# A change to a kernel

A Trainium2 kernel in raw Bass. Each change is traced through the code before it is run; then its result is given, and at the end why.

## The inputs

From the reference program:

~~~python
D_MODEL = 1024
BATCH = 1
SEQ = 512
DEPTH = 2
DEC_BATCH = 8
DEC_SEQ = 8
PAST_LEN = 256
PAGE_SIZE = 128
SSD_HEADS = 6
SSD_HEAD_DIM = 64
SSD_INNER = SSD_HEADS * SSD_HEAD_DIM
SSD_GROUPS = 2
SSD_STATE = 128
SSD_CONV = 4
SSD_CONV_DIM = SSD_INNER + 2 * SSD_GROUPS * SSD_STATE
SSD_CHUNK = 64
GLA_HEADS = 4
GLA_HEAD_K = 32
GLA_HEAD_V = 64
GLA_DK = GLA_HEADS * GLA_HEAD_K
GLA_DV = GLA_HEADS * GLA_HEAD_V
GLA_GATE_RANK = 16
GLA_TAU = 16.0
GLA_CHUNK = 16
ATT_HEADS = 6
ATT_HEAD_DIM = 64
ATT_DIM = ATT_HEADS * ATT_HEAD_DIM
DILATION_PATTERNS = ((128, 1), (512, 4), (2048, 16))
ATT_MAX_WINDOW = 2048
ATT_KEYS = DILATION_PATTERNS[0][0] // DILATION_PATTERNS[0][1] + 1
ATT_Q_BLOCK = 64
D_MIX = SSD_INNER + GLA_DV + ATT_DIM
IN_SPLITS = (SSD_INNER, SSD_CONV_DIM, SSD_HEADS,
             GLA_DK, GLA_DK, GLA_DV, GLA_DV, GLA_GATE_RANK,
             ATT_DIM, ATT_DIM, ATT_DIM)
D_IN_PROJ = sum(IN_SPLITS)
D_FF = ((8 * D_MODEL // 3 + 127) // 128) * 128
~~~

The reference program's inputs, by name, type and shape:

~~~text
x_prompt: float32 [1, 512, 1024]
x_sample: float32 [8, 8, 1024]
c_prompt: float32 [1, 1024]
c_sample: float32 [8, 1024]
state_ssd: float32 [2, 8, 6, 64, 128]
state_ssd_conv: float32 [2, 8, 3, 896]
state_gla: float32 [2, 8, 4, 32, 64]
cache_attn_k: float32 [2, 8, 256, 6, 64]
cache_attn_v: float32 [2, 8, 256, 6, 64]
w_in: float32 [2, 1024, 3222]
w_out: float32 [2, 1024, 1024]
ssd_conv_w: float32 [2, 4, 896]
ssd_conv_b: float32 [2, 896]
ssd_dt_bias: float32 [2, 6]
ssd_a_log: float32 [2, 6]
ssd_d: float32 [2, 6]
ssd_norm_w: float32 [2, 384]
gla_w_gate: float32 [2, 16, 128]
gla_b_gate: float32 [2, 128]
gla_norm_w: float32 [2, 64]
norm_w: float32 [2, 3, 1024]
w_mod: float32 [2, 1024, 9216]
b_mod: float32 [2, 9216]
ffn1_w_in: float32 [2, 1024, 5632]
ffn1_w_out: float32 [2, 2816, 1024]
ffn2_w_in: float32 [2, 1024, 5632]
ffn2_w_out: float32 [2, 2816, 1024]
norm_f: float32 [1024]
~~~

## The kernel

This version passes the check below. Parts that the changes do not touch are left out, as marked.

~~~python
import math
from contextlib import ExitStack
import concourse.bass as bass
from concourse import mybir
F32 = mybir.dt.float32
F32R = mybir.dt.float32r
I32 = mybir.dt.int32
ALU = mybir.AluOpType
ACT = mybir.ActivationFunctionType
AX = mybir.AxisListType
D = 1024
DEPTH = 2
SEQ = 512
# ... lines 14 to 17 left out
P = 128
# ... lines 19 to 32 left out
AH, AD = 6, 64
AI = AH * AD
NJ = AH * AD // P
NCH = SEQ // P
NTT = NCH + 1
# ... lines 38 to 48 left out
IN_UNITS = [("gqk", O_GQ, 256), ("lr", O_LR, 128), ("gv", O_GV, 256),
            ("aqk", O_AQ, 256), ("aqk", O_AQ + 256, 256), ("aqk", O_AQ + 512, 256),
            ("av", O_AV, 192), ("av", O_AV + 192, 192),
# ... lines 52 to 64 left out
def projection_groups():
    out = []
    for u, (kind, c0, width) in enumerate(IN_UNITS):
        nth = sum(1 for k, _, _ in IN_UNITS[:u] if k == kind)
        if kind in ("av", "gv"):
# ... lines 70 to 88 left out
def program(nc, A, O):
    ctx = ExitStack()
    with ctx:
# ... lines 92 to 98 left out
        def sem(name):
            if name not in stage_sems:
                stage_sems[name] = stage_ctx.enter_context(nc.semaphore(name))
            return stage_sems[name]
        retired = []
        def end_stage():
            for scope, _ in retired:
                scope.close()
            retired[:] = [(stage_ctx.pop_all(), list(stage_sems.values()))]
# ... lines 108 to 130 left out
        PS = ctx.enter_context(nc.psum_tensor("PS", [P, 8, 512], F32))
# ... lines 132 to 198 left out
        def unit_kind(n):
# ... lines 200 to 205 left out
            half, r = divmod(m, HF + DT)
# ... lines 207 to 339 left out
        def next_hi(e, unit):
            n, high, _ = unit
            e.wait_ge(w_ready[n % 2], 32 * (n // 2 + 1))
            e.activation(high, wslot[:, n % 2, 0:high.shape[-1]], ACT.Copy).then_inc(w_hi, 1)
        def next_lo(e, unit):
            n, high, low = unit
# ... lines 346 to 610 left out
        def prompt(h):
            return slice(h * HALF, min(SEQ, (h + 1) * HALF))
# ... lines 613 to 641 left out
        def tail_dve(e, q, m, banks, first_done, second_done, opening, before=lambda: None):
# ... lines 643 to 674 left out
        def ffn_block(l, q, k, m_gate, n0, next_units, pending):
# ... lines 676 to 678 left out
            if True:
# ... lines 680 to 757 left out
                with nc.Block(no_gpsimd_drain=True) as block:
# ... lines 759 to 946 left out
                    def _(e):
# ... lines 948 to 971 left out
                        def unit(half, n, i, opening=False, middle=None, ending=None):
                            g = tile_of(half, n, i)
                            u, s = g - PLAIN, unit_set(half, n)
                            if not opening:
                                gate_b(half, n - 1, i)
                            e.wait_ge(s_ready, 4 * u + 4)
                            hi_rest(n, i)
                            copy(g, 1, s1, s, 1)
                            if not opening or half == 0:
                                high_act(g - 1, g - 1 - half * HF)
                            if middle is None:
                                hi_gate(n + 1, i, lambda: e.wait_ge(prod, 6 * u + 2))
                            copy(g, 2, s2, s, 3)
                            if middle:
                                middle()
                            copy(g, 3, s7, s + 1, 4)
                            if middle is None:
                                e.wait_ge(s_ready, 4 * u + 7)
                                hi_sums()
                            e.wait_ge(comb, 3 * u + 1)
                            e.activation(s1, s1, ACT.Silu).then_inc(gate_ready, 1)
# ... lines 993 to 1061 left out
                        for half in range(2):
# ... lines 1063 to 1065 left out
                            unit(half, a, 0, opening=True)
                            if half == 0 and early:
                                keep_rows(-2)
                            pairs(e, a + 1, b - 1, lambda n, i: unit(half, n, i))
                            unit(half, b - 1, 0, middle=lambda: down_hi(e, b))
# ... lines 1071 to 1095 left out
                    def _(e):
# ... lines 1097 to 1153 left out
                        def unit(half, n, i, opening=False, middle=None):
                            g = tile_of(half, n, i)
                            u, s = g - PLAIN, unit_set(half, n)
                            if not opening:
                                second_half(g - 1)
                            if middle is None:
                                weight_sums(half, n + 1, i)
                            lo_rest(n, i, groups_of(g, 2))
                            if not opening or half == 0:
                                low_act(g - 1, g - 1 - half * HF)
                            if middle is None:
                                lo_gate(n + 1, i, groups_of(g + 1, 1))
                                last_sum(half, n + 1, i)
                            combine(s1, s + 2, 1, g, 2, 1)
                            if middle:
                                middle()
                            combine(s7, s, 2, g, 5, 3)
                            if middle is None:
                                lo_sums(groups_of(g + 1, 2))
                            combine(s2, s + 1, 3, g, 6, 2)
                            first_half(g)
# ... lines 1175 to 1277 left out
                        for half in range(2):
# ... lines 1279 to 1281 left out
                            unit(half, a, 0, opening=True)
                            pairs(e, a + 1, b - 1, lambda n, i: unit(half, n, i))
                            unit(half, b - 1, 0, middle=lambda: down_lo(e, b))
# ... lines 1285 to 1332 left out
        for l in range(DEPTH):
# ... lines 1334 to 1354 left out
            att_in = gla_in.enter_context(ExitStack())
            akT, av = scoped(att_in, "att_in", [(NJ, T), (NTT, AI)])
            gla_in2 = gla_in.enter_context(ExitStack())
            glr, gv = scoped(gla_in2, "gla_in", [(1, T), (NTT, GDV)])
            gqT, gkT, glr = gqk[:, 0, :], gqk[:, 1, :], glr[:, 0, :]
            oT = gqk
            q = "mx_"
            groups = GROUPS
            NG = len(groups)
            NU_IN = len(IN_UNITS)
            on_act = [g[1] in ("gr", "zx") or n % 2 == 0 for n, g in enumerate(groups)]
            kept_by = [sem("proj_kept_act") if a else sem("proj_kept_dve") for a in on_act]
            kept_no = [sum(1 for m in range(n + 1) if on_act[m] == on_act[n]) for n in range(NG)]
            last_group = [max(n for n, g in enumerate(groups) if g[0] == u) for u in range(NU_IN)]
            scope = ExitStack()
            hH, hL = [own(scope, q + n, [P, DT * T + P - TS], F32R) for n in ("hH", "hL")]
            own(scope, q + "weights", [P, 4 * SLOT])
            wH, wL = in_w
            att_t = own(scope, "att_prompt", [P, 2 * SEQ + 2 * SEQ + 2 * NCH * P])
            Sn, Pr, PT = carve(att_t, [(2, SEQ), (2, SEQ), (2, NCH, P)])
            tmp_t = own(scope, q + "tmp", [P, 2 * T])
            (tmp,), ts = carve(tmp_t, [(2, T)]), Sn[:, 0, :]
            pending = (2, 5)
            def bank_of(n):
                return 4 if n == 2 else 2 * (n % 2)
            def ring(d, h):
                m = (DT * h + d) % 4
                return tmp_t[:, m * HALF:m * HALF + prompt(h).stop - prompt(h).start]
            def tile_of_h(x, d, h):
                return x[:, d * T + prompt(h).start:d * T + prompt(h).stop]
            def samples_of_h(x):
                return x[:, 0:DT * T].rearrange("p (d t) -> p d t", t=T)[:, :, SEQ:T]
# ... lines 1387 to 1392 stand in the diff
            G, eG, kE, S0, St, Ws = carve(U_t, [(1, T), (1, T), (1, T), (NB, GDV), (2, GDV), (GH, TS)])
            X, qx, qE = carve(att_t, [(2, T), (2, T), (1, T)])
            kx = tmp
            (kEm,) = carve(att_t, [(NB, P)])
            masked = qx[:, 0, 0:GDV]
            cv = tmp
            oroot = [rms[:], tmp[:, 0, :]]
            cin_rows = gv.rearrange("p c v -> p (c v)")[:, 0:CT * P]
            G, ga, gb, eG, qE, kE, wg = [v[:, 0, :] for v in (G, eG, kE, eG, qE, kE, wg)]
            LEVELS = [None, 0, 1, 6, 5, 4, 3, 2]
            NLEV = len(LEVELS)
            HC = P // 2
            LEV_QK = [0] + [1 + 2 * n for n in range(NLEV - 1)]
            def lev_width(n):
                return T if n == 0 or LEVELS[n] <= 2 else SEQ
            def first(v, k):
                return v.rearrange("p (b t) -> p b t", t=2 ** (k + 1))[:, :, 0:2 ** k]
            def second(v, k):
                return v.rearrange("p (b t) -> p b t", t=2 ** (k + 1))[:, :, 2 ** k:2 ** (k + 1)]
            def lev_columns(n, v):
                return first(v, 0) if n == 0 else second(v, LEVELS[n])
            group_of = {k: min(n for n, g in enumerate(groups) if g[1] == k) for k in ("gqk", "lr", "gv", "aqk", "gr")}
            GATE_AT = group_of["gv"]
            LEV_AT = group_of["aqk"] - 1
            STATE_AT = LEV_AT + NLEV + 1
            group_of_tile = {g[4] - NJ: n for n, g in enumerate(groups) if g[1] == "zx"}
            ATT_FROM = last_group[max(u for u, x in enumerate(IN_UNITS) if x[0] in ("aqk", "av"))] + 1
            CONV_ORDER = [g[4] - NJ for g in groups if g[1] == "zx" and g[4] >= NJ]
            CIN_AT = 6
            def conv_of(s):
                i, odd = divmod(s - CIN_AT - 2, 2)
                return i if not odd and 0 <= i < CT else None
            SILU_AT = {19: CONV_ORDER[:3], 21: CONV_ORDER[3:6], 23: CONV_ORDER[6:]}
            DENSE_LAG = 2
            NS = NU + 3
            def group_at(s):
                n, part = divmod(s - DENSE_LAG, 2)
                return (ATT_FROM + n, part) if n >= 0 and ATT_FROM + n < NG else (None, 0)
            with nc.Block(no_gpsimd_drain=True) as block:
                @block.sync
                def _(e):
# ... lines 1434 to 1441 left out
                    for n in range(u_in + 2, u_out + 2):
                        if n == u_in + 4:
                            clear_retired(e)
                        if n == u_in + 11:
# ... lines 1446 to 1455 left out
                            for t in range(NTT):
# ... lines 1457 to 1462 left out
                                e.dma_start(dst, av[0:P if t < NCH else TS, t, :]).then_inc(sem("v_stored"), 16)
# ... lines 1464 to 1477 left out
                def _(e):
# ... lines 1479 to 1512 left out
                    def level(n):
# ... lines 1514 to 1524 left out
                        for c in range(NCH):
                            for h in range(GH):
                                r = slice(h * GK, (h + 1) * GK)
# ... lines 1528 to 1530 left out
                        if lev_width(n) == T:
                            for h in range(GH):
                                r = slice(h * GK, (h + 1) * GK)
# ... lines 1534 to 1546 left out
                    def gla_chunk(c):
# ... lines 1548 to 1556 left out
                        for p2 in range(2):
                            e.matmul(PS[:, 4 + p2, c * P:(c + 1) * P], St[:, c % 2, p2 * P:(p2 + 1) * P],
                                     qE[:, c * P:(c + 1) * P], start=True, stop=False, skip_group_check=True)
                            for h2 in range(2):
                                h = 2 * p2 + h2
                                ins = intra(PS[h2 * GV:(h2 + 1) * GV, 4 + p2, c * P:(c + 1) * P], slice(0, P), c,
                                            W[:, h, c * P:(c + 1) * P], h)
                        ins.then_inc(sem("gla_o"), 1)
                    def gla_sample_out():
                        e.wait_ge(sem("s0_loaded"), 16 * GH)
                        e.wait_ge(sem("gla_masked"), NCH)
                        for p2 in range(2):
                            for b in range(NB):
                                e.matmul(PS[:, 6, p2 * TS + b * NI:p2 * TS + (b + 1) * NI], S0[:, b, p2 * P:(p2 + 1) * P],
                                         qE[:, SEQ + b * NI:SEQ + (b + 1) * NI], start=(p2 == 0 and b == 0), stop=False,
                                         skip_group_check=True)
                        for h in range(GH):
                            p2, h2 = divmod(h, 2)
                            ins = intra(PS[h2 * GV:(h2 + 1) * GV, 6, p2 * TS:(p2 + 1) * TS], slice(0, TS), NCH,
                                        Ws[0:TS, h, :], h)
                        ins.then_inc(sem("gla_o"), 1)
                    def gla_norm_sums():
                        for p2 in range(2):
                            e.wait_ge(sem("o_squares"), p2 + 1)
                            e.wait_ge(sem("masks_loaded"), 16)
                            for h in range(2):
                                ins = e.matmul(PS[:, 4 + 2 * p2 + h, 0:HALF], bd64[:], halves(oroot[p2])[:, h, :],
                                               start=True, stop=True)
                            ins.then_inc(sem("o_sumsq"), 1)
                    def turn_cin():
                        e.wait_ge(sem("cin_loaded"), 16)
                        for c in range(CT):
                            ins = e.transpose(PS[:, 7, c * NC3:(c + 1) * NC3], cin_rows[0:NC3, c * P:(c + 1) * P],
                                              ident[0:NC3, 0:NC3])
                        ins.then_inc(sem("cin_turned"), 1)
                        e.wait_ge(sem("cin_kept"), 1)
                    def gla_sample_state():
                        e.wait_ge(sem("kEm_ready"), 1)
                        e.wait_ge(sem("o_root"), 2)
                        for b in range(NB):
                            ins = e.matmul(PS[:, 4 + b // 2, (b % 2) * GDV:(b % 2 + 1) * GDV], kEm[0:TS, b, :],
# ... lines 1598 to 1611 stand in the diff
                        for s in range(i + 1):
# ... lines 1613 to 1629 stand in the diff
                            e.wait_ge(sem(q + "h_ready"), lows(kt, h))
                            for c in range(2):
                                ins = products(e, [PS[:, bank_of(c) + h, 0:HALF]], [x[:, kt, c * P:(c + 1) * P] for x in w],
                                               [x_parts(hH, hL, kt)[h]], kt == 0, kt == DT - 1)
                                if h == 1 and kt == DT - 1:
                                    ins.then_inc(group_done, 1)
                    def third_group(h):
                        w = [slot_view(x, u_in + 1).rearrange("p (k n) -> p k n", k=DT) for x in (wH, wL)]
                        for kt in range(DT):
                            ins = products(e, [PS[:, bank_of(2) + h, 0:HALF]], [x[:, kt, :] for x in w],
                                           [x_parts(hH, hL, kt)[h]], kt == 0, kt == DT - 1)
                        return ins
                    e.wait_ge(w_split, u_in + 1)
                    first_groups(0)
                    second_sums(e, q)
                    e.wait_ge(w_split, u_in + 2)
                    third_group(0)
                    first_groups(1)
                    third_group(1).then_inc(group_done, 1)
                    e.wait_ge(sem("pads_ready"), 2)
                    for n in range(ATT_FROM):
                        if n >= 3:
                            group(n)
                        if n == GATE_AT:
                            gate_in()
                        if 0 <= n - LEV_AT < NLEV:
                            level(n - LEV_AT)
                        if n == STATE_AT:
                            turn_ke()
                        if 0 <= n - STATE_AT - 1 < NCH:
                            gla_chunk(n - STATE_AT - 1)
                        if n == STATE_AT + 1 + NCH:
                            gla_sample_out()
                        if n == STATE_AT + 2 + NCH:
                            gla_norm_sums()
                        if n == ATT_FROM - 1:
                            gla_sample_state()
                    for s in range(NS):
                        n, part = group_at(s)
                        if n is not None:
                            group(n, part, 2)
                        if s == 0:
# ... lines 1672 to 1683 stand in the diff
                    e.wait_ge(group_done, groups_after(u_in - 1) + n + 1)
                    def move(dst, src, f=None, scale=1.0):
                        if on_scalar:
                            return e.activation(dst, src, ACT.Copy if f is None else f, scale=scale)
                        if scale != 1.0:
                            return e.tensor_scalar(dst, src, scale, None, ALU.mult)
                        return e.tensor_copy(dst, src)
                    nt = P if c < NCH else TS
                    if kind == "aqk":
                        ins = move(halves((aqT if m < NJ else akT)[:, m % NJ, :]), bank2(b))
                    elif kind == "gqk":
                        if m == 0:
                            ins = move(halves(gqT), bank2(b), scale=GK ** -0.5)
                        else:
                            ins = move(halves(gkT), bank2(b))
                    elif kind == "lr":
                        move(halves(glr[0:RANK, :]), PS[0:RANK, b:b + 2, 0:HALF])
                        ins = move(halves(glr[DT_AT:DT_AT + SH, :]), PS[DT_AT:DT_AT + SH, b:b + 2, 0:HALF])
                    elif kind == "gr":
                        ins = move(halves(grT[:, m, :]), bank2(b), ACT.Silu)
                    elif kind in ("av", "gv"):
                        width = IN_UNITS[u][2]
                        dst = av[0:nt, c, m * width:(m + 1) * width] if kind == "av" else gv[0:nt, c, :]
                        ins = move(dst, PS[0:nt, b, 0:width])
                    elif m < 3:
                        ins = move(halves(zT[:, m, :]), bank2(b), ACT.Silu)
                    else:
                        t = m - 3
                        e.wait_ge(sem("gla_stored"), 16 * 2 * GH)
                        move(U[:, t, CONV - 1:CONV - 1 + HALF], PS[:, b, 0:HALF])
                        move(U[:, t, CONV - 1 + HALF:CONV - 1 + SEQ], PS[:, b + 1, 0:SEQ - HALF])
                        ins = move(Us[:, t, :, CONV - 1:],
                                   PS[:, b + 1, SEQ - HALF:HALF].rearrange("p (b i) -> p b i", i=NI))
                    ins.then_inc(kept_by[n], 1)
                @block.scalar
                def _(e):
                    def high(d, h):
                        e.wait_ge(sem(q + "t_ready"), DT * h + d + 1)
                        e.activation(tile_of_h(hH, d, h), ring(d, h), ACT.Identity, bias=mod_col(3, d))\
                            .then_inc(sem(q + "h_hi"), 1)
                    for d in range(DT):
                        high(d, 0)
                    second_root(e, q)
                    high(0, 1)
                    e.wait_ge(sem(q + "h_sample"), 1)
                    e.activation(samples_of_h(hH), ts.rearrange("p (d t) -> p d t", d=DT), ACT.Copy)\
                        .then_inc(sem(q + "h_hi_samples"), 1)
# ... lines 1731 to 1744 stand in the diff
                            .then_inc(sem("o_kept"), 1)
                    def lev_exp(n):
                        w = lev_width(n)
                        e.wait_ge(sem("lev_dist"), n)
                        e.activation(X[:, n % 2, 0:w], X[:, n % 2, 0:w], ACT.Exp).then_inc(sem("lev_exp"), 1)
                    def after_group(n):
                        if on_act[n]:
                            keep(e, n, True)
                        if n in last_group and groups[n][0] + 2 < NU_IN:
                            split_hi(e, wH, u_in + groups[n][0] + 2)
                    for n in range(ATT_FROM):
                        after_group(n)
                        if n == GATE_AT:
                            e.wait_ge(sem("gate_abs"), 1)
                            e.activation(ga, ga, ACT.Exp, scale=-1.0).then_inc(sem("gate_exp"), 1)
                            e.wait_ge(sem("dt_kept"), 4)
                            e.activation(dt_abs, dt_abs, ACT.Exp, scale=-1.0).then_inc(sem("dt_exp"), 1)
                            e.wait_ge(sem("ssd_params"), 16 * 3)
                            e.activation(alog6, alog6, ACT.Exp).then_inc(sem("dt_ln"), 1)
                            e.wait_ge(sem("gate_exp"), 1)
                            e.activation(ga, ga, ACT.Ln, bias=ones[:, 0:1]).then_inc(sem("gate_ln"), 1)
                            e.wait_ge(sem("dt_one"), 1)
                            e.activation(dt_ln, dt_one, ACT.Ln).then_inc(sem("dt_ln"), 1)
                        if n == GATE_AT + 2:
                            e.wait_ge(sem("g_sum"), 1)
                            e.activation(eG, G, ACT.Exp).then_inc(sem("eG_ready"), 1)
                            e.wait_ge(sem("g_end"), 2)
                            e.activation(kE, gb, ACT.Exp, scale=-1.0).then_inc(sem("kE_exp"), 1)
                            lev_exp(1)
                        if n == GATE_AT + 3:
                            lev_exp(2)
                        if 0 <= n - LEV_AT < NLEV - 3:
# ... lines 1777 to 1786 left out
                                .then_inc(sem("oT_kept"), 1)
                            e.wait_ge(sem("oT_kept"), 2)
                            for p2 in range(2):
                                e.activation(oroot[p2], oT[:, p2, :], ACT.Square).then_inc(sem("o_squares"), 1)
                        if n == STATE_AT + 2 + NCH:
                            for p2 in range(2):
                                e.wait_ge(sem("o_sumsq"), p2 + 1)
                                e.activation(halves(oroot[p2]), bank2(4 + 2 * p2), ACT.Sqrt, scale=1.0 / GV, bias=epsc[:])\
                                    .then_inc(sem("o_root"), 1)
                    def first_tap(i):
                        t = CONV_ORDER[i]
                        w0, cb = convw[:, t:t + 1], cols[:, R_CONVB + t:R_CONVB + t + 1]
                        n = group_of_tile[t]
                        e.wait_ge(kept_by[n], kept_no[n])
                        if i == 0:
                            e.wait_ge(sem("u_pads"), 1)
                            e.wait_ge(sem("cin_kept"), 1)
                            e.wait_ge(sem("o_scaled"), 2)
                        if i >= 2:
                            e.wait_ge(sem("conv_done"), i - 1)
                        e.activation(cv[:, i % 2, 0:SEQ], U[:, t, 0:SEQ], ACT.Identity, scale=w0, bias=cb)\
                            .then_inc(sem("conv_first"), 1)
                        e.activation(cv[:, i % 2, SEQ:T].rearrange("p (b i) -> p b i", i=NI), Us[:, t, :, 0:NI],
                                     ACT.Identity, scale=w0, bias=cb).then_inc(sem("conv_first"), 1)
                    for s in range(NS):
                        if 1 <= s <= NU:
                            exps(s - 1)
                        n, part = group_at(s)
                        if part:
                            after_group(n)
                        if conv_of(s) is not None:
                            first_tap(conv_of(s))
# ... lines 1819 to 1825 stand in the diff
                    link = Link(e, q + "norm_step")
                    s3 = ts.rearrange("p (d t) -> p d t", d=DT)
                    s4 = ts.rearrange("p (d b i) -> p d b i", d=DT, i=NI)
                    def scale_half(d, h):
                        if DT * h + d >= 4:
                            e.wait_ge(sem(q + "h_ready"), lows((d - 4) % DT, h if d >= 4 else 0))
                        scale_x(e, 1, d, h, ring(d, h)).then_inc(sem(q + "t_ready"), 1)
                    def low(d, h):
                        e.wait_ge(sem(q + "h_hi"), DT * h + d + 1)
                        shift_low(e, 1, d, tile_of_h(hL, d, h), ring(d, h), tile_of_h(hH, d, h))\
                            .then_inc(sem(q + "h_ready"), 1)
                    scale_half(0, 0)
                    for d in range(1, DT):
                        scale_half(d, 0)
                        low(d - 1, 0)
                    low(DT - 1, 0)
                    finish_x(e, q, pending, small[:, 512:512 + TS])
                    sample_scale(e, link, 1, s4)
                    second_inverse(e, q)
                    scale_half(0, 1)
                    sample_rms(e, link, s3)
                    sample_shift(e, 1, s4).then_inc(sem(q + "h_sample"), 1)
                    scale_half(1, 1)
                    e.wait_ge(sem(q + "h_hi_samples"), 1)
                    e.tensor_tensor(samples_of_h(hL), s3, samples_of_h(hH).bitcast(F32), ALU.subtract)\
                        .then_inc(sem(q + "h_ready"), 1)
                    low(0, 1)
                    for d in range(2, DT):
                        scale_half(d, 1)
                        low(d - 1, 1)
                    low(DT - 1, 1)
# ... lines 1857 to 1863 stand in the diff
                        e.scalar_tensor_tensor(out=Sn[:, u % 2, 0:w], in0=PS[:, 4 + u % 2, 0:w], scalar=-scale,
                                               in1=nwin[:, SEQ - w:SEQ], op0=ALU.mult, op1=ALU.add)\
                            .then_inc(sem("neg_scores"), 1)
# ... lines 1867 to 1879 stand in the diff
                        e.tensor_copy(PT[:, u % 2, 0:i + 1, :],
                                      PS[:, 6, 0:(i + 1) * P].rearrange("p (s t) -> p s t", t=P))\
                            .then_inc(sem("pt_kept"), 1)
                    gla = Link(e, "gla_step")
                    def gates():
                        e.wait_ge(sem("gate_in"), 1)
                        e.tensor_scalar(halves(G), bank2(4), cols[:, R_BGATE:R_BGATE + 1], None, ALU.add)\
                            .then_inc(sem("gate_biased"), 1)
                        e.wait_ge(sem("gate_biased"), 1)
                        absolute(e, ga, G).then_inc(sem("gate_abs"), 1)
                        gla(e.tensor_scalar(gb, G, 0.0, None, ALU.min))
                    dt = Link(e, "dt_step")
                    by_head = lambda x: x.rearrange("p (c h) -> p c h", h=SH)
                    def dt_in():
                        e.wait_ge(sem("ssd_params"), 16 * 3)
                        e.wait_ge(sem("dt_zero"), 1)
                        e.wait_ge(sem("dt_turned"), 1)
                        n = NCH * SH
                        e.tensor_tensor(by_head(dt_x[:, 0:n]), by_head(PS[:, 6, 0:n]), bc(bias6, 1, NCH), ALU.add)\
                            .then_inc(sem("dt_kept"), 1)
                        e.tensor_tensor(dt_x[0:TS, n:], PS[0:TS, 6, n:n + SH], bias6[0:TS], ALU.add)\
                            .then_inc(sem("dt_kept"), 1)
                        e.wait_ge(sem("dt_kept"), 2)
                        absolute(e, dt_abs, dt_x).then_inc(sem("dt_kept"), 1)
                        e.tensor_scalar(dt_pos, dt_x, 0.0, None, ALU.max).then_inc(sem("dt_kept"), 1)
                        e.wait_ge(sem("dt_exp"), 1)
                        e.tensor_scalar(dt_one, dt_abs, 1.0, None, ALU.add).then_inc(sem("dt_one"), 1)
                    def dt_out():
                        for h2 in range(2):
                            r = slice(h2 * 64, (h2 + 1) * 64)
                            e.tensor_copy(dcol[r, :], d6[r, h2:SH:2])
                        e.tensor_tensor(batch4, bsel[:, 0:NB // 2], bsel[:, NB // 2:], ALU.add)
# ... lines 1912 to 1922 left out
                    def gla_norm(p2):
                        e.wait_ge(sem("o_root"), p2 + 1)
                        gla(e.reciprocal(oroot[p2], oroot[p2]))
                        e.tensor_tensor(oT[:, p2, :], oT[:, p2, :], oroot[p2], ALU.mult).then_inc(sem("o_scaled"), 1)
# ... lines 1927 to 2046 left out
                            for h in range(GH):
                                lev_keep(v, h)
                            if v == 0:
                                e.wait_ge(sem("kE_exp"), 1)
                                e.tensor_tensor(kE, kE, gkT, ALU.mult).then_inc(sem("kE_ready"), 1)
                                e.wait_ge(sem("eG_ready"), 1)
                                e.tensor_tensor(qE, eG, gqT, ALU.mult).then_inc(sem("kE_ready"), 1)
                        if n == STATE_AT:
                            e.wait_ge(sem("kEt_kept"), 2)
                            e.tensor_tensor(kEm[0:TS], bc(kEt[0:TS, NCH, :], 1, NB), bc(bsel[:], 2, P), ALU.mult)\
                                .then_inc(sem("kEm_ready"), 1)
                            e.wait_ge(sem("gla_zero"), 2)
                        if 0 <= n - STATE_AT - 1 < NCH:
                            gla_state(n - STATE_AT - 1)
                        if n == STATE_AT + 2 + NCH:
                            dt_out()
                        if n == STATE_AT + 1 + NCH:
                            e.wait_ge(sem("gla_o"), NCH + 1)
                            e.tensor_tensor(S0[:], S0[:], bc(eG[:, SEQ + NI - 1:T:NI], 2, GDV), ALU.mult)\
                                .then_inc(sem("gla_new"), 1)
                        if n == ATT_FROM - 1:
                            e.wait_ge(sem("gla_new"), 1)
                            e.wait_ge(sem("gla_new_local"), 1)
                            flat = S0.rearrange("p b v -> p (b v)")
                            e.tensor_tensor(flat, PS[:, 4:8, :].rearrange("p b n -> p (b n)"), flat, ALU.add)\
                                .then_inc(sem("gla_new"), 1)
                    for s in range(NS):
                        if 1 <= s <= NU:
                            normalize(s - 1)
                        n, part = group_at(s)
                        if part:
# ... lines 2078 to 2093 stand in the diff
            gla_in2.close()
            end_stage()
            scope = ExitStack()
            ring, qbd, KT, Sd, PTd, ktok, rows = scoped(
                scope, "dec", [(4, 2, AI), (NJ, 2, P), (2, NJ, PAST), (NJ, PAST + TS), (NJ, 5 * P), (2, AI), (1, CT * P)])
            (h0T, xdt, Bt, Gm, E_, EC, cbm, xdE, xdEs, ST, Btm, aexp, yb) = scoped(
                scope, "ssd", [(2, SI), (2, SI), (2, SG * SN), (2, SH * P), (2, SH, P), (2, SH, P), (SG, P),
                               (1, SI), (1, SI), (2, SI), (NB // 2, SG * SN), (SH, SP_), (2 * NJ, P)])
            h0n, stT = scoped(scope, "ssd_out", [(NB, NJ, P), (NJ, P)])
            rows, xdE, xdEs = rows[:, 0, :], xdE[:, 0, :], xdEs[:, 0, :]
            def key_rows(t):
                return ktok[:, t, :] if t < 2 else h0n[:, t - 2].rearrange("p j n -> p (j n)")
            nmaxd, rsumd = small[:, 2 * NU:2 * NU + NJ], small[:, 2 * NU + NJ:2 * NU + 2 * NJ]
            R3 = SH // SG
            PSf = PS.rearrange("p b n -> p (b n)")
            dec_scores, new_scores = PSf[:, 0:NJ * PAST], PSf[:, NJ * PAST:NJ * (PAST + TS)]
            ring_loaded = [sem(f"ring_loaded{i}") for i in range(4)]
            ORD = [0, 1, 2, NCH, 3]
            NP_ = len(ORD)
            NK = 2 * NP_
            KEYS_AT = [(0, 1), (2, 3), (4, 5), (6, 7)]
            NKB = len(KEYS_AT)
            VALUES_AT = {NK - 3: (0, 2, 4, 6), NK - 2: (1, 3, 5, 7)}
            V_ORDER = [b for k in sorted(VALUES_AT) for b in VALUES_AT[k]]
            PNEW = 4 * P
            def masked_p(j, m, s):
                at = (2 * m + s) * P
                return PTd[:, j, at:at + P]
            NEW_BANKS = (2, 3, 0)
            ssd_stored = sem("ssd_stored")
            def prompts_before(p):
                return sum(1 for c in ORD[:p] if c < NCH)
            def tok(c):
                return (slice(c * P, (c + 1) * P), P) if c < NCH else (slice(SEQ, T), TS)
            with nc.Block(no_gpsimd_drain=True) as block:
# ... lines 2129 to 2174 left out
                def _(e):
# ... lines 2176 to 2183 left out
                    def segments(k):
                        p, g = divmod(k, 2)
# ... lines 2186 to 2206 left out
                    def outputs(p):
# ... lines 2208 to 2219 left out
                        for h in range(SH):
                            j, h2 = divmod(h, 2)
# ... lines 2222 to 2245 left out
                    def old_state_out(p, b):
                        e.wait_ge(sem("h0T_kept"), b + 1)
                        for h in range(SH):
                            j, h2 = divmod(h, 2)
# ... lines 2250 to 2254 left out
                    def new_states(half):
# ... lines 2256 to 2261 left out
                        r = slice(32 * half, 32 * half + 32)
                        for h in range(SH):
                            j, h2 = divmod(h, 2)
# ... lines 2265 to 2296 left out
                    def scores(b):
                        if b == 0:
                            e.wait_ge(sem("ktok_kept"), NTT)
                            e.wait_ge(sem("qbd_ready"), 4)
                        e.wait_ge(sem("ky_kept"), b + 1)
                        r = slice(32 * (b // 2), 32 * (b // 2) + 32)
                        for j in range(NJ):
                            ins = e.matmul(dec_scores[r, j * PAST:(j + 1) * PAST], qbd[:, j, b % 2, r], KT[:, b % 2, j, :],
                                           start=(b % 2 == 0 and j % 2 == 0), stop=(b % 2 == 1), skip_group_check=True)
                        ins.then_inc(sem("k_used"), 1)
# ... lines 2307 to 2318 left out
                    def values_of_new():
                        e.wait_ge(sem("dec_pt_kept"), NJ)
                        for j in range(NJ):
                            e.matmul(PS[:, 1, j * P:(j + 1) * P], PTd[0:TS, j, PNEW:PNEW + P],
                                     av[0:TS, NCH, j * P:(j + 1) * P], start=(j == 0), stop=False, skip_group_check=True)
                    def values(bs):
                        first = V_ORDER.index(bs[0])
                        for i in range(4):
                            e.wait_ge(ring_loaded[i], 16 * (2 + first // 4 + 1))
                        for j in range(NJ):
                            for s in range(2):
                                for i, b in enumerate(bs):
                                    r = slice(32 * (b // 2), 32 * (b // 2) + 32)
                                    ins = e.matmul(PS[r, 1, j * P:(j + 1) * P], masked_p(j, b % 2, s)[:, r],
                                                   ring[:, i, s, j * P:(j + 1) * P], start=False,
                                                   stop=(first == 4 and s == 1), skip_group_check=True)
                        ins.then_inc(sem("v_used"), 1)
# ... lines 2336 to 2346 left out
                    for k in range(NK):
                        p, g = divmod(k, 2)
                        if k == NKB + 1:
                            segments(k + 1)
                        for b in KEYS_AT[k] if k < NKB else ():
                            turn_keys(b)
                            if b >= 1:
                                scores(b - 1)
                            if g == 1 and b == KEYS_AT[k][0]:
                                segments(k + 1)
                        if k == NKB:
                            scores(NB - 1)
# ... lines 2359 to 2361 left out
                        if k in VALUES_AT:
                            values(VALUES_AT[k])
# ... lines 2364 to 2407 left out
                def _(e):
                    def exps(k):
                        p, g = divmod(k, 2)
                        c = ORD[p]
                        _, n = tok(c)
                        hs = slice(g * R3, (g + 1) * R3)
# ... lines 2414 to 2442 left out
                    for k in range(NK):
                        p, g = divmod(k, 2)
# ... lines 2445 to 2469 left out
                    for h2 in range(2):
                        r = slice(h2 * AD, (h2 + 1) * AD)
# ... lines 2472 to 2488 left out
                def _(e):
# ... lines 2490 to 2508 left out
                    def causal(k):
                        p, g = divmod(k, 2)
# ... lines 2511 to 2517 left out
                    def parts(k):
                        p, g = divmod(k, 2)
                        c = ORD[p]
                        s, n = tok(c)
                        hs = slice(g * R3, (g + 1) * R3)
                        half = slice(g * R3 * SP_, (g + 1) * R3 * SP_)
# ... lines 2524 to 2571 left out
                    def new_state(b):
                        half, q = divmod(b, NB // 2)
# ... lines 2574 to 2582 left out
                    for h2 in range(2):
                        for m in range(2):
                            r = slice(h2 * AD, (h2 + 1) * AD)
# ... lines 2586 to 2593 left out
                    for k in range(NK):
                        p, g = divmod(k, 2)
# ... lines 2596 to 2821 left out
_OUTS = [("y_p", (1, SEQ, D)), ("y_s", (NB, NI, D)),
# ... lines 2823 to 2825 left out
         ("k_p", (DEPTH, 1, SEQ, AH, AD)), ("k_s", (DEPTH, NB, NI, AH, AD)),
         ("v_p", (DEPTH, 1, SEQ, AH, AD)), ("v_s", (DEPTH, NB, NI, AH, AD))]
# ... lines 2828 to 2833 left out
    arrays, ins, outs = {}, {}, {}
# ... lines 2835 to 2837 left out
        ins[name] = nc.dram_tensor(f"in_{name}", a.shape, _mybir.dt.from_np(a.dtype), kind="ExternalInput").ap()
# ... lines 2839 to 2843 left out
~~~

## The check

Each version is built for the chip and then run in the instruction-level simulator with its race detector on. The run must end, and the outputs must be finite and agree with the reference within bounds. A version can fail by a data race, a semaphore race, a deadlock, NaN or inf, wrong values, a read of memory that it has not written, or a refusal by the build. The simulator fills memory that was never written with NaN and refuses most reads of bytes that still belong to an earlier tile.

## Change 1, to the kernel above

~~~diff
--- before.py
+++ after.py
@@ -1387,6 +1387,8 @@
             def lows(d, h):
                 return d + 1 if h == 0 else DT + 1 + d + 1
             NU = AH * NCH
+            def unit(u):
+                return 2 * (u // (2 * NCH)) + u % 2, u // 2 % NCH
             scale = AD ** -0.5
             nmax, rsum = small[:, 0:NU], small[:, NU:2 * NU]
             W, kEt, wg = carve(mix_t, [(GH, SEQ), (NTT, P), (1, P)])
@@ -1598,14 +1600,14 @@
                                            gv[0:TS, NCH, :], start=True, stop=True)
                         ins.then_inc(sem("gla_new_local"), 1)
                     def scores(u):
-                        h, i = divmod(u, NCH)
+                        h, i = unit(u)
                         r = slice((h % 2) * AD, (h % 2 + 1) * AD)
                         if u >= 2:
-                            e.wait_ge(sem("neg_scores"), u - 1)
+                            e.wait_ge(sem("neg_scores"), u if u % 2 == 0 else u - 1)
                         e.matmul(PS[:, 4 + u % 2, 0:(i + 1) * P], aqT[r, h // 2, i * P:(i + 1) * P],
                                  akT[r, h // 2, 0:(i + 1) * P], start=True, stop=True).then_inc(sem("scored"), 1)
                     def turn(u):
-                        i = u % NCH
+                        _, i = unit(u)
                         e.wait_ge(sem("p_ready"), u + 1)
                         if u >= 1:
                             e.wait_ge(sem("pt_kept"), u)
@@ -1613,17 +1615,18 @@
                             ins = e.transpose(PS[:, 6, s * P:(s + 1) * P], Pr[:, u % 2, s * P:(s + 1) * P], ident[:])
                         ins.then_inc(sem("pt_turned"), 1)
                     def values(u):
-                        h, i = divmod(u, NCH)
-                        r = slice((h % 2) * AD, (h % 2 + 1) * AD)
-                        e.wait_ge(sem("pt_kept"), u + 1)
-                        if u >= 1:
+                        _, i = unit(u)
+                        e.wait_ge(sem("pt_kept"), u + 2)
+                        if u >= 2:
                             e.wait_ge(sem("o_kept"), u)
-                        if u == CIN_AT - 3:
+                        if u == CIN_AT - 4:
                             turn_cin()
                         for s in range(i + 1):
-                            ins = e.matmul(PS[r, 7, 0:P], av[:, s, h * AD:(h + 1) * AD], PT[:, u % 2, s, :],
-                                           start=(s == 0), stop=(s == i))
-                        ins.then_inc(sem("o_done"), 1)
+                            for v in (u, u + 1):
+                                h, _ = unit(v)
+                                ins = e.matmul(PS[(h % 2) * AD:(h % 2 + 1) * AD, 7, 0:P], av[:, s, h * AD:(h + 1) * AD],
+                                               PT[:, v % 2, s, :], start=(s == 0), stop=(s == i))
+                        ins.then_inc(sem("o_done"), 2)
                     def first_groups(h):
                         w = [slot_view(x, u_in).rearrange("p (k n) -> p k n", k=DT) for x in (wH, wL)]
                         for kt in range(DT):
@@ -1672,12 +1675,13 @@
                             for m in range(ATT_FROM - 2, ATT_FROM):
                                 e.wait_ge(kept_by[m], kept_no[m])
                             e.wait_ge(sem("gla_new"), 2)
-                        if s < NU:
+                        if s < NU and s % 2 == 0:
                             scores(s)
+                            scores(s + 1)
+                        if 0 <= s - 4 < NU and s % 2 == 0:
+                            values(s - 4)
                         if 0 <= s - 2 < NU:
                             turn(s - 2)
-                        if 0 <= s - 3 < NU:
-                            values(s - 3)
                 def keep(e, n, on_scalar):
                     u, kind, form, c, m = groups[n]
                     b = bank_of(n)
@@ -1731,14 +1735,14 @@
                     for d in range(1, DT):
                         high(d, 1)
                     def exps(u):
-                        w = (u % NCH + 1) * P
+                        w = (unit(u)[1] + 1) * P
                         e.wait_ge(sem("neg_max"), u + 1)
                         if u >= 2:
                             e.wait_ge(sem("pt_turned"), u - 1)
                         e.activation(Pr[:, u % 2, 0:w], Sn[:, u % 2, 0:w], ACT.Exp, scale=-1.0, bias=nmax[:, u:u + 1],
                                      accum_out=rsum[:, u:u + 1]).then_inc(sem("exps_done"), 1)
                     def o_copy(u):
-                        h, i = divmod(u, NCH)
+                        h, i = unit(u)
                         r = slice((h % 2) * AD, (h % 2 + 1) * AD)
                         e.wait_ge(sem("o_done"), u + 1)
                         e.activation(aqT[r, h // 2, i * P:(i + 1) * P], PS[r, 7, 0:P], ACT.Copy)\
@@ -1819,7 +1823,8 @@
                         for t in SILU_AT.get(s, ()):
                             e.wait_ge(sem("conv_done"), CONV_ORDER.index(t) + 1)
                             e.activation(xc[:, t, :], xc[:, t, :], ACT.Silu)
-                        if 0 <= s - 3 < NU:
+                        if 0 <= s - 4 < NU and s % 2 == 0:
+                            o_copy(s - 4)
                             o_copy(s - 3)
                 @block.vector
                 def _(e):
@@ -1857,7 +1862,7 @@
                     e.wait_ge(sem("masks_loaded"), 16)
                     link = Link(e, "att_step")
                     def negate(u):
-                        w = (u % NCH + 1) * P
+                        w = (unit(u)[1] + 1) * P
                         e.wait_ge(sem("scored"), u + 1)
                         if u >= 2:
                             e.wait_ge(sem("exps_done"), u - 1)
@@ -1867,13 +1872,13 @@
                         e.wait_ge(sem("neg_scores"), u + 1)
                         e.tensor_reduce(nmax[:, u:u + 1], Sn[:, u % 2, 0:w], AX.X, ALU.min).then_inc(sem("neg_max"), 1)
                     def normalize(u):
-                        w = (u % NCH + 1) * P
+                        w = (unit(u)[1] + 1) * P
                         e.wait_ge(sem("exps_done"), u + 1)
                         link(e.reciprocal(rsum[:, u:u + 1], rsum[:, u:u + 1]))
                         e.tensor_scalar(Pr[:, u % 2, 0:w], Pr[:, u % 2, 0:w], rsum[:, u:u + 1], None, ALU.mult)\
                             .then_inc(sem("p_ready"), 1)
                     def keep_pt(u):
-                        i = u % NCH
+                        _, i = unit(u)
                         e.wait_ge(sem("pt_turned"), u + 1)
                         if u >= 2:
                             e.wait_ge(sem("o_done"), u - 1)
@@ -2078,16 +2083,16 @@
                             after_group(n)
                         if s < NU:
                             negate(s)
-                        if 0 <= s - 2 < NU:
-                            keep_pt(s - 2)
-                        if s in (1, 4):
-                            gla_norm(s // 4)
                         if s == CIN_AT:
                             e.wait_ge(sem("gla_stored"), 16 * 2 * GH)
                             e.wait_ge(sem("cin_turned"), 1)
                             e.tensor_copy(Us[:, :, :, 0:CONV - 1],
                                           PS[:, 7, 0:CT * NC3].rearrange("p (c b r) -> p c b r", c=CT, b=NB))\
                                 .then_inc(sem("cin_kept"), 1)
+                        if 0 <= s - 2 < NU:
+                            keep_pt(s - 2)
+                        if s in (1, 4):
+                            gla_norm(s // 4)
                         if conv_of(s) is not None:
                             taps(conv_of(s))
             scope.close()
~~~

### Trace

**Step 1. The hunks in order.**
- `unit(u)` is new and maps a unit to (head, query chunk).
- PE `scores`: new index and new `neg_scores` wait; banks 4 and 5.
- PE `turn`: index only; bank 6.
- PE `values`: does a pair of units in bank 7, new `pt_kept` and `o_kept` waits, `turn_cin` at `u == CIN_AT - 4`, `o_done` +2.
- PE loop: scores in pairs, values before turn, lag 4 on even steps.
- ACT: `exps` width, `o_copy` index, two copies on even steps.
- DVE: widths in `negate`, `normalize`, `keep_pt`; the cin copy moves ahead of `keep_pt`.

**Step 2. The mapping.** AH = 6 and NCH = 4, so NU = 24. `2 * (u // 8) + u % 2, u // 2 % 4` gives u=0 (0,0), u=1 (1,0), u=2 (0,1), u=7 (1,3), u=8 (2,0), u=23 (5,3). All 24 pairs appear once. Widths are (i+1)*128, at most 512 fp32, one bank. The name `unit` also occurs in `ffn_block`, but as functions local to its engine bodies, and as a parameter of `next_hi`. No printed line rebinds it in `program`. Hidden lines cannot be judged.

**Step 3. Can scores overwrite a bank not yet read?** Step 2 runs `scores(2)` with `neg_scores >= 2`, so units 0 and 1 are both read. `scores(3)` waits 2 and needs `negate(1)`, whose count is 2. At step 22, `scores(22)` waits 22 and `scores(23)` waits 22; bank 5 last held unit 21, count 22. At step 0 neither waits, but `gla_new >= 2` precedes both and covers banks 4:8. The two matmuls use rows 0-63 and 64-127, different row tiles, and write banks 4 and 5. The same-bank row-tile hazard that the Trainium skill gives under PSUM collisions is therefore absent.

**Step 4. Pr and Sn slots.** `negate(u)` still waits for `exps_done >= u - 1`, so exps(u-2) has read Sn. `exps(u)` waits `pt_turned >= u - 1`, so turn(u-2) has read Pr. `turn(u)` waits `pt_kept >= u`, so bank 6 is free. Units are still handled in numeric order, so these counts hold.

**Step 5. Does `keep_pt` overwrite PT before both matmul sets read it?** `o_done` takes values 0, 2, 4, ... `keep_pt(2)` rewrites slot 0 and waits for 1, which only the pair (0,1) at 2 meets. `keep_pt(3)` rewrites slot 1 and waits for 2. `keep_pt(4)` waits for 3, met at 4 by pair (2,3). `keep_pt(23)` waits for 22, met by pair (20,21). Slot 1's previous user was 21. An increment of 2 lands whole, on the last matmul, and the skill's TensorE page says matmuls complete in program order, so it also covers the even head's matmul.

**Step 6. Is +2 legal on a compute instruction?** The general page says compute semaphores increment by 1, as opposed to 16 for DMA. Whether that is a refusal for 2 is not stated by the Trainium skill. The visible code does not use another. This remains a small risk.

**Step 7. Bank 7 with two open groups.** For pair (2,3), i=1: s=0 starts partitions 0-63, then starts 64-127; s=1 accumulates each and stops each. The outputs are 64 partitions, quadrants 0-1 and 2-3. "PSUM — Partial Sum Buffer" states that `first_mm` clears only the bank times the written quadrants, and that groups in different quadrants of one bank are independent. Thus the second start does not clear the first head's bits. Both use all 128 contraction rows, so they are column tiles of the same row extent. The calls carry no `skip_group_check`; a checker keyed by bank alone would object, one keyed by quadrant would not. The hardware rule favours the latter.

**Step 8. Bank 7 readers.** `values(2)` waits `o_kept >= 2`, both copies of pair 0. `values(22)` waits 22. `o_copy(0)` waits `o_done >= 1` and `o_copy(1)` waits 2; both pass at 2, when no PE write to bank 7 is outstanding. `o_copy` overwrites `aqT` for its own (head, chunk), whose only reader here is its own scores, issued and completed earlier on PE. No other unit reads those rows and columns.

**Step 9. Deadlock, general even step s.** PE: `scores(s)` needs negate(s-1), DVE step s-1. `values(s-4)` needs `pt_kept` s-2, from keep_pt(s-3) in DVE step s-1, and `o_kept` s-4, from ACT step s-2. `turn(s-2)` needs normalize(s-2), DVE step s-1. So PE needs only earlier steps of others. ACT: `exps(s-1)` needs negate(s-1) and turn(s-3), both of step s-1; its copies need PE step s. DVE: `normalize(s-1)` needs ACT's exps at the start of step s; `keep_pt(s-2)` needs turn(s-2) and `o_done >= s-3`. At s=4 this is `o_done >= 1`, and values(0) precedes turn(2) on PE. At odd s, such as 5, keep_pt(3) waits 2, already given at step 4. No cycle results.

**Step 10. The cin exchange.** At step 6 PE runs scores(6), scores(7), then values(2), where `u == CIN_AT - 4` is true. After `o_kept >= 2`, `turn_cin` writes bank 7 and blocks on `cin_kept`. turn(4) lies behind it. Would DVE block first in keep_pt(4), which needs `pt_turned` 5? The moved block now comes first: normalize(5), negate(6), cin copy, keep_pt(4). normalize(5) needs exps(5), which needs turn(3), PE step 5. negate(6) needs scores(6), already issued. The move closes this cycle. ACT's first tap is at step 8, so it does not block step 6. `gla_stored` and `cin_loaded` come from queue lines left out; the step of their consumers is unchanged.

**Step 11. The dense and convolution work.** `group(n, part, 2)` stays ahead of scores, and `bank_of` keeps those groups in banks 0-3: only n == 2 uses 4, and that is before the loop. `first_tap(0)` at step 8 waits `o_scaled >= 2`, given by `gla_norm` at DVE steps 1 and 4. Moving `gla_norm` past the cin branch changes nothing, since 6 is not 1 or 4.

**Step 12. The tail.** NS = 27, so s runs to 26. turn(23) and keep_pt(23) are at 25. values(22) at 26 waits `pt_kept >= 24`, which is the final count. o_copy(22) and o_copy(23) follow at ACT step 26. No unit is dropped, and `o_kept` gains 24 as before.

**Step 13. Weighing.** No certain fault was found. The riskiest new access is the interleaved pair of groups in bank 7; it rests on `PS[(h % 2) * AD:(h % 2 + 1) * AD, 7, 0:P]`, which keeps the starts in disjoint quadrants, and on `e.wait_ge(sem("o_kept"), u)`. The remaining doubts are a builder objection to the +2 or to the interleaving. The forecast is a pass.

Verdict before the run: it passes the check (chance of passing: 84 in 100).

### Result

The version passed the check. It also gave the right result on a Trainium2 chip.

## Why change 1 passed

A near version deadlocked:

~~~text
DeadlockException: Deadlock detected!
simulate(): machine quiescent with 23 timeline(s) still parked — deadlock:
  Core 0: PE waits for DVE, DVE waits for PE.
  The program has branches, so an instruction said to be still to come may never run.
  Core 0: PE is stuck at I-5893 (Matmult, kernel.py:1627): cin_kept (Sem215) is 0 and must be >= 1. DVE I-7324 (TensorCopy, kernel.py:2093) would add 1, but comes 3 instructions after I-7320, where DVE is stuck.
[cut]
~~~

From that version to this one:

~~~diff
--- before.py
+++ after.py
@@ -2084,8 +2084,4 @@
                         if s < NU:
                             negate(s)
-                        if 0 <= s - 2 < NU:
-                            keep_pt(s - 2)
-                        if s in (1, 4):
-                            gla_norm(s // 4)
                         if s == CIN_AT:
                             e.wait_ge(sem("gla_stored"), 16 * 2 * GH)
@@ -2094,4 +2090,8 @@
                                           PS[:, 7, 0:CT * NC3].rearrange("p (c b r) -> p c b r", c=CT, b=NB))\
                                 .then_inc(sem("cin_kept"), 1)
+                        if 0 <= s - 2 < NU:
+                            keep_pt(s - 2)
+                        if s in (1, 4):
+                            gla_norm(s // 4)
                         if conv_of(s) is not None:
                             taps(conv_of(s))
~~~

The easiest place to break is loop step 6, where `CIN_AT` is 6. The change runs `values(s - 4)` before `turn(s - 2)`, and `values(2)` now calls `turn_cin()`. PE therefore blocks on `e.wait_ge(sem("cin_kept"), 1)` with `turn(4)` still behind it.

On DVE, `keep_pt(4)` waits for `pt_turned` 5, which only `turn(4)` supplies. In the near version `keep_pt(s - 2)` stands ahead of the `if s == CIN_AT:` block. DVE then waits for PE, while PE waits for the copy that raises `cin_kept`. The message names the PE half: `cin_kept` is 0, and DVE I-7324 comes 3 instructions after I-7320, where DVE is stuck. It does not print I-7320's wait; that is likely `keep_pt(4)`.

The passing version places the copy first. Before it at step 6 stand `normalize(5)`, which needs `turn(3)` from PE step 5, and `negate(6)`, which needs `scores(6)`, issued before `values(2)`. The copy runs, PE is released and `turn(4)` follows. The deciding rule comes from the code: each queue stops at its first unmet wait, so a block that frees another engine must not stand behind a wait on that engine's later work.

Bank 7 holds because the paired outputs are partitions 0-63 and 64-127. The PSUM page makes groups in different quadrants of one bank independent.

The trace in hindsight. The forecast was right. Step 10 decided it: it followed `turn_cin`, `turn(4)` and `keep_pt(4)` through step 6 and found that the moved block closes the cycle, which the near version's message bears out. The result settles the doubts of steps 6 and 7 for this kernel: neither the `o_done` increment of 2 nor the two interleaved groups in bank 7 was refused, and the chip run also gave the right result. Step 10 left the `gla_stored` and `cin_loaded` producers to unprinted lines, and step 2 left open a hidden rebinding of `unit`; the pass shows that neither did harm here.

To carry over. When a change moves a blocking handshake ahead of other work on one engine, list what now stands behind it, and check that the partner engine reaches its answering increment before any wait on that work.
